# Sharing the first down-projection weight splits (chunks 3 to 5) between the scalar and vector engines, with the pool engine keeping the chunk count

A Trainium2 kernel in raw Bass, reviewed for correctness before it was run.

## The reference

~~~python
import math
import jax, jax.numpy as jnp
from jax import lax
import numpy as np
D_MODEL = 1024
BATCH = 1
SEQ = 1024
DEPTH = 1
DEC_BATCH = 1
DEC_SEQ = 32
PAST_LEN = 128
CHUNK = 64
Q_BLOCK = 128
RET_HEADS = 4
RET_DK = 128
RET_DV = 256
DA_HEADS = 4
DA_DK = 128
DA_DV = 256
D_FF = 2816
CONV_W = 3
PLE_DIM = 256
ROPE_THETA = 10000.0
EPS = 1e-6
RET_QK = RET_HEADS * RET_DK
RET_V = RET_HEADS * RET_DV
DA_QK = DA_HEADS * 2 * DA_DK
DA_V = DA_HEADS * DA_DV
IN_WIDTHS = (RET_QK, RET_QK, RET_V, RET_V, DA_QK, DA_QK, DA_V, D_MODEL, D_MODEL)
D_IN = sum(IN_WIDTHS)
SPLIT_IDX = [int(v) for v in np.cumsum(IN_WIDTHS)[:-1]]
kernel_name = 'hybrid_retention_diffattn_stream_step'
def rms_norm(x, g=None):
    xf = x.astype(jnp.float32)
    y = xf * lax.rsqrt(jnp.mean(xf * xf, axis=-1, keepdims=True) + EPS)
    if g is not None:
        y = y * g.astype(jnp.float32)
    return y.astype(x.dtype)
def rope(x, pos):
    d = x.shape[-1]
    inv = ROPE_THETA ** (-jnp.arange(0, d, 2, dtype=jnp.float32) / d)
    ang = pos.astype(jnp.float32)[:, None] * inv[None, :]
    ang = jnp.concatenate([ang, ang], axis=-1)
    shape = (1, pos.shape[0]) + (1,) * (x.ndim - 3) + (d,)
    cos = jnp.cos(ang).reshape(shape)
    sin = jnp.sin(ang).reshape(shape)
    xf = x.astype(jnp.float32)
    rot = jnp.concatenate([-xf[..., d // 2:], xf[..., :d // 2]], axis=-1)
    return (xf * cos + rot * sin).astype(x.dtype)
def ret_log_gamma():
    return jnp.log(1.0 - jnp.exp2(-5.0 - jnp.arange(RET_HEADS, dtype=jnp.float32)))
def retention_chunk(q, k, v, S, log_g):
    C = q.shape[1]
    idx = jnp.arange(C, dtype=jnp.float32)
    diff = idx[:, None] - idx[None, :]
    decay = jnp.where(diff >= 0, jnp.exp(log_g[:, None, None] * jnp.maximum(diff, 0.0)), 0.0)
    scores = jnp.einsum('bihd,bjhd->bhij', q, k) * decay[None]
    intra = jnp.einsum('bhij,bjhe->bihe', scores, v)
    q_decay = jnp.exp((idx + 1.0)[:, None] * log_g[None, :])
    inter = jnp.einsum('bihd,bhde->bihe', q, S) * q_decay[None, :, :, None]
    k_decay = jnp.exp((C - 1.0 - idx)[:, None] * log_g[None, :])
    S_new = jnp.exp(C * log_g)[None, :, None, None] * S + jnp.einsum('bjhd,bjhe->bhde', k * k_decay[None, :, :, None], v)
    return intra + inter, S_new
def retention_prompt(q, k, v, log_g):
    B, S = q.shape[:2]
    n = S // CHUNK
    def to_chunks(t):
        return t.reshape((B, n, CHUNK) + t.shape[2:]).transpose(1, 0, 2, 3, 4)
    def step(state, xs):
        qc, kc, vc = xs
        o, state = retention_chunk(qc, kc, vc, state, log_g)
        return state, o
    S0 = jnp.zeros((B, RET_HEADS, RET_DK, RET_DV), jnp.float32)
    S_fin, o = lax.scan(step, S0, (to_chunks(q), to_chunks(k), to_chunks(v)))
    o = o.transpose(1, 0, 2, 3, 4).reshape(B, S, RET_HEADS, RET_DV)
    return o, S_fin
def diff_core(q, k, v, mask, lam):
    s = jnp.einsum('bqhmd,bkhmd->bhmqk', q, k, preferred_element_type=jnp.float32) * (DA_DK ** -0.5)
    if mask is not None:
        s = jnp.where(mask, s, jnp.finfo(jnp.float32).min)
    p = jax.nn.softmax(s, axis=-1)
    a = p[:, :, 0] - lam * p[:, :, 1]
    return jnp.einsum('bhqk,bkhe->bqhe', a.astype(v.dtype), v)
def diff_attn_prompt(q, k, v, lam):
    B, S = q.shape[:2]
    nb = S // Q_BLOCK
    qb = q.reshape(B, nb, Q_BLOCK, DA_HEADS, 2, DA_DK).transpose(1, 0, 2, 3, 4, 5)
    k_chunk = jnp.arange(S) // CHUNK
    def one_block(args):
        qi, bi = args
        q_chunk = (bi * Q_BLOCK + jnp.arange(Q_BLOCK)) // CHUNK
        mask = k_chunk[None, :] <= q_chunk[:, None]
        return diff_core(qi, k, v, mask, lam)
    o = lax.map(one_block, (qb, jnp.arange(nb)))
    return o.transpose(1, 0, 2, 3, 4).reshape(B, S, DA_HEADS, DA_DV)
def layer(x, ple, pos, past, lp, layer_idx):
    B, T, _ = x.shape
    h = rms_norm(x, lp['g_mix'])
    z = h @ lp['w_in']
    rq, rk, rv, rg, dq, dk, dv, ga, gb = jnp.split(z, SPLIT_IDX, axis=-1)
    log_g = ret_log_gamma()
    rq = rope(rq.reshape(B, T, RET_HEADS, RET_DK), pos).astype(jnp.float32)
    rk = (rope(rk.reshape(B, T, RET_HEADS, RET_DK), pos) * (RET_DK ** -0.5)).astype(jnp.float32)
    rv = rv.reshape(B, T, RET_HEADS, RET_DV).astype(jnp.float32)
    if past is None:
        o_r, S_new = retention_prompt(rq, rk, rv, log_g)
    else:
        o_r, S_new = retention_chunk(rq, rk, rv, past[2].astype(jnp.float32), log_g)
    o_r = rms_norm(o_r).astype(x.dtype).reshape(B, T, RET_V) * jax.nn.silu(rg)
    branch_a = o_r @ lp['w_ret_br']
    lam_init = 0.8 - 0.6 * math.exp(-0.3 * layer_idx)
    lam = (jnp.exp(jnp.sum(lp['lam_q1'].astype(jnp.float32) * lp['lam_k1'].astype(jnp.float32)))
           - jnp.exp(jnp.sum(lp['lam_q2'].astype(jnp.float32) * lp['lam_k2'].astype(jnp.float32))) + lam_init)
    dq = rope(rms_norm(dq.reshape(B, T, DA_HEADS, 2, DA_DK), lp['g_qn']), pos)
    dk = rope(rms_norm(dk.reshape(B, T, DA_HEADS, 2, DA_DK), lp['g_kn']), pos)
    dv = dv.reshape(B, T, DA_HEADS, DA_DV)
    if past is None:
        o_d = diff_attn_prompt(dq, dk, dv, lam)
    else:
        k_all = jnp.concatenate([past[0].astype(dk.dtype), dk], axis=1)
        v_all = jnp.concatenate([past[1].astype(dv.dtype), dv], axis=1)
        o_d = diff_core(dq, k_all, v_all, None, lam)
    o_d = (rms_norm(o_d, lp['g_dnorm']) * (1.0 - lam_init)).reshape(B, T, DA_V)
    branch_b = o_d @ lp['w_da_br']
    m = jax.nn.sigmoid(ga) * branch_a + jax.nn.sigmoid(gb) * branch_b
    x = x + m @ lp['w_out']
    u = rms_norm(x, lp['g_ffn']) @ lp['w_up']
    buf = jnp.zeros((B, CONV_W - 1, 2 * D_FF), u.dtype) if past is None else past[3].astype(u.dtype)
    u_full = jnp.concatenate([buf, u], axis=1)
    cw = lp['conv_w']
    c = sum(cw[j] * u_full[:, j:j + T] for j in range(CONV_W)) + lp['conv_b']
    cg, cv = jnp.split(c, 2, axis=-1)
    x = x + (jax.nn.silu(cg) * cv) @ lp['w_down']
    conv_new = u_full[:, -(CONV_W - 1):]
    x = x + jax.nn.sigmoid(rms_norm(x, lp['g_ple']) @ lp['w_ple_gate']) * (ple @ lp['w_ple'])
    return x, (dk, dv, S_new, conv_new)
def setup_inputs(seed: int = 0) -> dict:
    key = jax.random.key(seed)
    ks = iter(jax.random.split(key, 32))
    def nrm(shape, scale):
        return jax.random.normal(next(ks), shape, jnp.float32) * scale
    def gain(shape):
        return 1.0 + nrm(shape, 0.02)
    return {
        'x_prompt': nrm((BATCH, SEQ, D_MODEL), 1.0),
        'x_sample': nrm((DEC_BATCH, DEC_SEQ, D_MODEL), 1.0),
        'cache_k': nrm((DEPTH, DEC_BATCH, PAST_LEN, DA_HEADS, 2, DA_DK), 1.0),
        'cache_v': nrm((DEPTH, DEC_BATCH, PAST_LEN, DA_HEADS, DA_DV), 1.0),
        'state_ret': nrm((DEPTH, DEC_BATCH, RET_HEADS, RET_DK, RET_DV), 0.3),
        'state_conv': nrm((DEPTH, DEC_BATCH, CONV_W - 1, 2 * D_FF), 1.0),
        'p_prompt': nrm((DEPTH, BATCH, SEQ, PLE_DIM), 1.0),
        'p_sample': nrm((DEPTH, DEC_BATCH, DEC_SEQ, PLE_DIM), 1.0),
        'g_mix': gain((DEPTH, D_MODEL)),
        'w_in': nrm((DEPTH, D_MODEL, D_IN), D_MODEL ** -0.5),
        'g_qn': gain((DEPTH, DA_DK)),
        'g_kn': gain((DEPTH, DA_DK)),
        'lam_q1': nrm((DEPTH, DA_DK), 0.1),
        'lam_k1': nrm((DEPTH, DA_DK), 0.1),
        'lam_q2': nrm((DEPTH, DA_DK), 0.1),
        'lam_k2': nrm((DEPTH, DA_DK), 0.1),
        'g_dnorm': gain((DEPTH, DA_DV)),
        'w_ret_br': nrm((DEPTH, RET_V, D_MODEL), RET_V ** -0.5),
        'w_da_br': nrm((DEPTH, DA_V, D_MODEL), DA_V ** -0.5),
        'w_out': nrm((DEPTH, D_MODEL, D_MODEL), D_MODEL ** -0.5),
        'g_ffn': gain((DEPTH, D_MODEL)),
        'w_up': nrm((DEPTH, D_MODEL, 2 * D_FF), D_MODEL ** -0.5),
        'conv_w': nrm((DEPTH, CONV_W, 2 * D_FF), CONV_W ** -0.5),
        'conv_b': nrm((DEPTH, 2 * D_FF), 0.02),
        'w_down': nrm((DEPTH, D_FF, D_MODEL), D_FF ** -0.5),
        'g_ple': gain((DEPTH, D_MODEL)),
        'w_ple_gate': nrm((DEPTH, D_MODEL, D_MODEL), D_MODEL ** -0.5),
        'w_ple': nrm((DEPTH, PLE_DIM, D_MODEL), PLE_DIM ** -0.5),
    }
def reference(x_prompt, x_sample, cache_k, cache_v, state_ret, state_conv, p_prompt, p_sample,
              g_mix, w_in, g_qn, g_kn, lam_q1, lam_k1, lam_q2, lam_k2, g_dnorm, w_ret_br, w_da_br,
              w_out, g_ffn, w_up, conv_w, conv_b, w_down, g_ple, w_ple_gate, w_ple):
    pos_p = jnp.arange(x_prompt.shape[1])
    pos_s = PAST_LEN + jnp.arange(x_sample.shape[1])
    yp, ys = x_prompt, x_sample
    kp, ks_, vp, vs, rp, rs, cp, cs = [], [], [], [], [], [], [], []
    for i in range(DEPTH):
        lp = dict(g_mix=g_mix[i], w_in=w_in[i], g_qn=g_qn[i], g_kn=g_kn[i], lam_q1=lam_q1[i],
                  lam_k1=lam_k1[i], lam_q2=lam_q2[i], lam_k2=lam_k2[i], g_dnorm=g_dnorm[i],
                  w_ret_br=w_ret_br[i], w_da_br=w_da_br[i], w_out=w_out[i], g_ffn=g_ffn[i],
                  w_up=w_up[i], conv_w=conv_w[i], conv_b=conv_b[i], w_down=w_down[i],
                  g_ple=g_ple[i], w_ple_gate=w_ple_gate[i], w_ple=w_ple[i])
        yp, (k1, v1, s1, c1) = layer(yp, p_prompt[i], pos_p, None, lp, i)
        ys, (k2, v2, s2, c2) = layer(ys, p_sample[i], pos_s,
                                     (cache_k[i], cache_v[i], state_ret[i], state_conv[i]), lp, i)
        kp.append(k1); ks_.append(k2); vp.append(v1); vs.append(v2)
        rp.append(s1); rs.append(s2); cp.append(c1); cs.append(c2)
    return (yp, ys, jnp.stack(kp), jnp.stack(ks_), jnp.stack(vp), jnp.stack(vs),
            jnp.stack(rp), jnp.stack(rs), jnp.stack(cp), jnp.stack(cs))
_drawn_inputs = setup_inputs
def setup_inputs(seed=0):
    import zlib
    import numpy as np
    out = dict(_drawn_inputs(seed))
    spreads = {}
    factors = {'g_qn': 6.474, 'g_dnorm': 6.877, 'g_ffn': 2.92, 'conv_b': 4.584, 'g_ple': 8.0}
    for name, (base, spread) in spreads.items():
        noise = np.random.default_rng([zlib.crc32(name.encode()), seed]).standard_normal(out[name].shape)
        drawn = base * np.exp(spread * noise) if base else spread * noise
        out[name] = __import__('jax').numpy.asarray(drawn.astype(out[name].dtype))
    for name, factor in factors.items():
        out[name] = (out[name] * factor).astype(out[name].dtype)
    return out
~~~

## The kernel before

This version passed the check below.

Parts that the change does not touch are left out, as marked.

~~~python
import math
from contextlib import ExitStack
import concourse.bass as bass
from concourse import mybir
F32 = mybir.dt.float32
F32R = mybir.dt.float32r
ALU = mybir.AluOpType
ACT = mybir.ActivationFunctionType
AX_X = mybir.AxisListType.X
P = 128
D = 1024
KT = D // P
NP = 1024
NS = 32
NT = NP + NS
PAST = 128
TILES = NP // P + 1
LAST = TILES - 1
THIRD = NT // 3
HEADS = 4
DK, DV = 128, 256
FF = 2816
FT = FF // P
GAP = 2
UW = NT + 2 * GAP
CW = UW - GAP
EPS = 1e-6
LAM_INIT = 0.8 - 0.6 * math.exp(-0.3 * 0)
MASKED = -1e30
SLOTS = 8
RAW = 4
C_RQ, C_RK, C_RV, C_RG, C_DQ, C_DK, C_DV, C_GA = 0, 512, 1024, 2048, 3072, 4096, 5120, 6144
GATES = 24
FIRST = 15
U_RET = FIRST
U_DIFF = U_RET + 4 * HEADS
U_BRIDGE = U_DIFF + 3
U_B = U_DIFF + 1 + 8 * HEADS
U_UP = U_B + 24
PLAIN = 2
BILINEAR = FT - PLAIN
U_DOWN = U_UP + 2 * PLAIN
U_PLE = U_DOWN + 3 * 24
A_DIFF = FIRST + 1
A_UP = A_DIFF
A_PLE = A_UP + 2 * PLAIN
RET_TILES = HEADS * TILES
PERIOD = TILES + 3
DIFF_STEPS = (HEADS - 1) * PERIOD + TILES + 5
EARLY = 3
PA_SLOT, PB_SLOT = 0, 4
BRIDGE_SLOT = 3
DIFF_GATE_SLOTS = (3, 7)
GATE_BANKS = (3, 2, 0, 1, 3, 2)
L_B1 = TILES
L_B2 = L_B1
L_FFN = L_B2 + 48
H_DOWN = L_FFN + 24
H_PLE = H_DOWN + 3 * FT
# ... lines 60 to 62 left out
def fill_at(step, lag):
    h, k = divmod(step - lag - TILES, PERIOD)
    return (h, k) if 0 <= h < HEADS and k < 3 else None
def freed(i, n):
    return n if i == 0 else n - 1
L_DOWN = L_FFN + 24
L_PLE = L_DOWN + 3 * FT
PG_SLOTS = (4, 5, 2)
PLE_SLOTS = (3, 8)
DOWN_SLOTS = (4, 5, 6, 0, 7, 1, 2, 3)
HALF = NT // 2
QUARTER = HALF // 2
KH = KT // 2
RAW_HALVES = 6
NEEDS = {"P1": ("V1", "Y11"), "P2": ("V2", "Y21"), "P3": ("S4", "Y22"), "P4": ("G2", "T4"),
         "P5": ("S1", "T1"), "P6": ("S2", "T2"), "P7": ("S3", "T3")}
ORDER = ("P1", "P6", "P7", "P4", "P5", "P2", "P3")
SUMS = ("U1", "U2", "G first", "V kept", "G second", "V first", "V second")
RAW_ORDER = ("V1", "G1", "G2", "V2")
ROUNDED = ("V1", "G2", "V2", "S2", "S3", "S1", "S4")
PREPARED = ("-V1", "S1", "S2", "S3", "S4", "-S2", "-S3", "-G2", "-S1", "-V2", "-S4")
HID_GROUPS = (0, 3, 7, 11, 16, FT - 1, FT)
CHUNKS, RING = 36, 6
GATE_PIECES = 4
SQ_DOWN, SSQ_DOWN = 24, 21
HC = 2 * P + 4
def rows(i):
    return P if i < LAST else NS
def products_done(p, name):
    return 7 * p + ORDER.index(name) + 1
def added(p, name):
    return 7 * p + SUMS.index(name) + 1
def prepared(p, name):
    return 11 * p + PREPARED.index(name) + 1
def rounded(p, name):
    return 7 * p + ROUNDED.index(name) + 1
def kernel_program(nc, t):
    with ExitStack() as ctx:
        def sb(name, shape, dt=F32):
            return ctx.enter_context(nc.sbuf_tensor(name, shape, dt))
        def sem(name):
            return ctx.enter_context(nc.semaphore(name))
        def dram(name, shape):
            return nc.dram_tensor(name, shape, F32, kind="Internal").ap()
        w_raw_at = -(-nc.sbuf_base // 32) * 32
        w_raw = sb("w_raw", [P, RAW, 8 * P])
        w_hi = sb("w_hi", [P, SLOTS, 8 * P], F32R)
        w_lo_at = -(-nc.sbuf_base // 32) * 32
        w_lo = sb("w_lo", [P, SLOTS, 8 * P], F32R)
        w_hi_at = w_raw_at + 4 * RAW * 8 * P
        w_all = nc.alloc_sbuf_tensor_at("w_all", [P, 2 * SLOTS * 8 * P], F32R, offset=w_hi_at)
        w_sum = nc.alloc_sbuf_tensor_at("w_sum", [P, 2 * SLOTS * 8 * P], F32, offset=w_hi_at)
        raw_half = nc.alloc_sbuf_tensor_at("raw_half", [P, RAW_HALVES, KH * P], F32, offset=w_raw_at)
        t_left = nc.alloc_sbuf_tensor_at("t_left", [P, 8 * P + 2 * 8 * P], F32R, offset=w_raw_at + 4 * 3 * 8 * P)
        x_late = nc.alloc_sbuf_tensor_at("x_late", [P, 4, D], F32, offset=w_lo_at + 4 * 4 * 8 * P)
        a_hi = sb("a_hi", [P, KT * NT], F32R)
# ... lines 119 to 139 left out
        ps = ctx.enter_context(nc.psum_tensor("ps", [P, 8, 512], F32))
# ... lines 141 to 159 left out
        def gate_done(m):
            return A_PLE + (m + 1 if m < 2 else 4 * m - 1)
        def gate_unit(m):
            return m if m < 2 else m + 2
        def ple_done(m):
# ... lines 165 to 167 left out
        def acc(n):
            b = 3 * (n % 2)
            return ps[:, b:b + 3, 0:THIRD]
        def wk(w, slot, k):
            return w[:, slot, k * P:(k + 1) * P]
        xin = scr[:, 0:5 * D].rearrange("p (b n) -> p b n", b=5)
# ... lines 174 to 190 left out
        class Carve:
            def __init__(self, tensor, words):
                self.tensor, self.words, self.at = tensor, words, 0
            def take(self, n):
# ... lines 195 to 265 left out
        S = {n: sem(n) for n in names.split()}
# ... lines 267 to 292 left out
        def done(eng, name, n):
            sem_name, base = later[name]
            eng.wait_ge(S[sem_name], base + n)
        def signal(instruction, name, n=1):
            instruction.then_inc(S[later[name][0]], n)
        def half_landed(eng, q):
# ... lines 299 to 305 left out
        def lo_half(p, product, tensor=None):
            at = 9 * 8 * P + (7 * (1 - p % 2) + ORDER.index(product)) * KH * P
            return (w_all if tensor is None else tensor)[:, at:at + KH * P]
        def hi_at(s):
            return 0 if s == 7 else 3 * 8 * P if s == 8 else (2 + s) * 8 * P
        def lo_at(s):
            return 8 * P if s == 7 else 15 * 8 * P if s == 8 else (9 + s) * 8 * P
        def down_slot(j):
            return DOWN_SLOTS[j % SLOTS]
        def t1_hi(kk, c):
# ... lines 316 to 372 left out
        def product(m):
            return spare(m % 2)
        def down_words(j):
            return 8 * P if j % 3 < 2 else (FT - 16) * P
        def third_of(v, c):
# ... lines 378 to 408 left out
        def _(sp):
# ... lines 410 to 412 left out
            def weights(before, j, src, wait=True):
                if wait:
                    sp.wait_ge(S["w_split"], before + (j - 3))
                dst = w_raw[:, j % RAW, 0:src.shape[1] * src.shape[2]]
                sp.dma_start(dst.rearrange("p (k c) -> p k c", k=src.shape[1]), src).then_inc(w_landed[j % RAW], 16)
            def first_weights(j):
                weights(0, j, w_in[:, :, C_RG + j * P:C_RG + (j + 1) * P], wait=False)
# ... lines 420 to 464 left out
            def load_half(p, name):
                n = RAW_ORDER.index(name)
                q, c, k0 = 4 * p + n, (0 if name[0] == "G" else FF) + (PLAIN + p) * P, KH * (name[1] == "2")
                if q < RAW_HALVES:
                    sp.wait_ge(S["w_split"], U_UP + q // 2 + 1)
                    sp.wait_ge(S["piece_free"], 2 * (CHUNKS - RING + q + 1))
                elif n < 2:
# ... lines 472 to 519 left out
        def _(pool):
            def split(before, j, slot, words=8 * P, others=0):
                landed = (before + (j - j % RAW)) * 4 + 16
                pool.wait_ge(w_landed[j % RAW], landed)
                pool.sem_inc(S["w_begun"], 1)
                raw = w_raw[:, j % RAW, 0:words]
# ... lines 526 to 529 left out
                pool.tensor_scalar(hi, raw, 1.0, 0.0, ALU.mult, ALU.add).then_inc(S["w_hi_done"], 1)
                pool.wait_ge(S["w_hi_done"], before + (j + 1 - others))
                pool.tensor_tensor(lo, raw, hi.bitcast(F32), ALU.subtract).then_inc(S["w_split"], 1)
            for j in range(8):
                if j:
# ... lines 535 to 569 left out
                    else:
                        pool.wait_ge(S["acc_done"], A_DIFF)
                    split(0, unit + 6 + j, DIFF_GATE_SLOTS[j])
            for j in range(8):
                if j == 0:
                    pool.wait_ge(S["pa_done"], HEADS * TILES)
                    pool.wait_ge(S["a_done"], HEADS * TILES - 1)
                if j in DIFF_GATE_SLOTS:
                    wait_piece(pool, HEADS - 1, 4 + (j == DIFF_GATE_SLOTS[1]), S["gate_part"])
                if j == PB_SLOT:
                    pool.wait_ge(S["pb_done"], HEADS * TILES)
                split(U_B, j, j)
            for b in range(1, 3):
                for j in range(8):
                    pool.wait_ge(S["piece_done"], 24 * b - 8 + j + 1)
                    split(0, U_B + 8 * b + j, j)
            for j in range(4):
                pool.wait_ge(S["piece_done"], 64 + j + 1)
                split(U_UP, j, j)
            final = BILINEAR - 1
            for j in range(8):
                name = {3: "P6", 4: "P5", 5: "P5", 6: "P2", 7: "P3"}.get(j)
                done(pool, "product_done", products_done(final, name) if name else products_done(final - 1, "P3"))
                if j == 6:
                    pool.wait_ge(S["lo_done"], L_DOWN + FT - 1)
                split(U_DOWN, j, down_slot(j), words=down_words(j))
            def down_lo(before, j):
                slot, words = down_slot(j), down_words(j)
                pool.wait_ge(S["down_hi"], before + (j - 7))
                pool.tensor_tensor(w_all[:, lo_at(slot):lo_at(slot) + words], w_raw[:, j % RAW, 0:words],
                                   w_all[:, hi_at(slot):hi_at(slot) + words].bitcast(F32),
                                   ALU.subtract).then_inc(S["w_split"], 1)
            for j in range(8, 24):
                down_lo(0, j)
            with pool.Fori(1, 3) as third:
                for j in range(24):
                    down_lo(third * 24, j)
            for m in range(2):
                pool.wait_ge(S["down_done"], 22 + m)
                split(U_PLE, m, PG_SLOTS[m], others=64)
            pool.wait_ge(S["lo_done"], L_PLE + 3 * KT)
            pool.wait_ge(S["down_done"], 24)
            for j in range(2):
                split(U_PLE, 2 + j, PLE_SLOTS[j], others=64)
            for m in range(2, 8):
                if m > 2:
                    pool.wait_ge(S["acc_done"], gate_done(m - 3))
                split(U_PLE, gate_unit(m), PG_SLOTS[m % 3], others=64)
        @block.tensor
        def _(pe):
            def three(out, lhs, rhs, start, stop):
                pe.matmul(out, lhs[0], rhs[0], start=start, stop=False)
                pe.matmul(out, lhs[0], rhs[1], start=False, stop=False)
                return pe.matmul(out, lhs[1], rhs[0], start=False, stop=stop)
            def bank_piece(n, slot, k, c):
                at = slice(k * NT + c * THIRD, k * NT + (c + 1) * THIRD)
                return three(acc(n)[:, c, :], (wk(w_hi, slot, k), wk(w_lo, slot, k)),
                             (a_hi[:, at], a_lo[:, at]), k == 0, k == KT - 1)
            def feature_tile(n, slot, release=False):
                for k in range(KT):
                    for c in range(3):
                        last = bank_piece(n, slot, k, c)
                    if release and k < KT - 1:
                        last.then_inc(S["a_used"], 1)
                return last
            def up_pair(sums):
                for c in range(3):
                    for m in range(2):
                        if c == 0:
                            pe.wait_ge(S["w_split"], U_UP + m + 1)
                        pe.wait_ge(S["piece_free"], 67 + c + 3 * m)
                        for k in range(KT):
# ... lines 642 to 666 left out
            def first_gate(n, c, k0=0, k1=KT):
                if c == 0 and k0 == 0:
                    pe.wait_ge(S["w_split"], n + 1)
                pe.wait_ge(S["lo_done"], 3 * (c + 1))
                if n == 1 and c:
# ... lines 672 to 689 left out
            half = KT // 2
            pe.wait_ge(S["w_split"], 1)
            pe.wait_ge(S["hi_done"], 3)
            first_passes(0, ((w_hi, a_hi), (w_lo, a_hi)), k1=half)
# ... lines 694 to 706 left out
            def gate_tile(j):
                pe.wait_ge(S["w_split"], j + 1)
                pe.wait_ge(S["acc_free"], j - 1)
                feature_tile(j, j % SLOTS).then_inc(S["acc_done"], 1)
# ... lines 711 to 726 left out
            for j in range(5, FIRST - 1):
                gate_tile(j)
            def gate_third(bank, slot, c, k0=0, k1=KT):
                for k in range(k0, k1):
                    at = slice(k * NT + c * THIRD, k * NT + (c + 1) * THIRD)
# ... lines 732 to 749 left out
            j = FIRST - 1
            pe.wait_ge(S["w_split"], j + 1)
            pe.wait_ge(S["acc_free"], j - 1)
            for c in range(3):
                gate_third(c, j % SLOTS, c).then_inc(S["acc_done" if c == 2 else "gate_part"], 1)
            for s in range(RET_TILES + 4):
                n = s
                if n < RET_TILES:
                    h, i = divmod(n, TILES)
                    if i == 0:
                        pe.wait_ge(S["w_split"], U_RET + 4 * h + 4)
                    if n >= 3:
                        pe.wait_ge(S["rope_done"], 2 * (n - 2))
# ... lines 763 to 766 left out
                    if n == LAST:
                        pe.wait_ge(S["x_ev"], TILES + len(pairs) * 2)
                    project(n % 3, i, 4 * (h % 2), 4 * (h % 2) + 4).then_inc(S["ret_proj"], 1)
                c = s - RET_TILES
                if 0 <= c < 3:
                    if c == 0:
                        pe.wait_ge(S["w_split"], U_BRIDGE + 1)
                    pe.wait_ge(S["v_done"], RET_TILES - 2 + c)
                    pe.wait_ge(S["rope_done"], 2 * (RET_TILES - 2 + c))
# ... lines 776 to 816 left out
                if n == RET_TILES - 1:
                    pe.wait_ge(S["w_split"], U_DIFF + 3)
                    pe.wait_ge(S["gate_ev"], GATE_PIECES - 1)
                    project(0, 0, PA_SLOT, PA_SLOT + 3, k1=EARLY)
# ... lines 821 to 829 left out
            def gate_half(h, k0):
                if k0 == 0:
                    pe.wait_ge(S["w_split"], 8 * h + (U_DIFF + 8))
                    pe.wait_ge(S["d_rope"], 2 * (h * TILES + TILES - 1))
                    pe.wait_ge(S["d_v"], h * TILES + TILES - 1)
                return gate_third(GATE_BANKS[0], DIFF_GATE_SLOTS[0], 0, k0, k0 + KT // 2)
            def gate_fill(h, n):
                if n < 2:
                    pe.wait_ge(S["w_split"], 8 * h + (U_DIFF + 8 + n))
                if n < 2:
                    pe.wait_ge(S["d_rope"], 2 * (h * TILES + TILES - 1))
# ... lines 841 to 891 left out
            def branch_piece(p):
                b, c, m = p // 24, p // 8 % 3, p % 8
                if c == 0:
                    pe.wait_ge(S["w_split"], U_B + 8 * b + m + 1)
                bank_clear(p)
                if m == 0 and b == 0:
# ... lines 898 to 909 left out
            for s in range(DIFF_STEPS):
                now, turned, scored, weighed, normed = (tile_at(s, lag) for lag in range(5))
                fill = fill_at(s, 0)
                if now and now[2]:
                    h, i, n = now
                    if i == 0:
                        pe.wait_ge(S["w_split"], 8 * h + (U_DIFF + 4))
                        wait_piece(pe, h - 1, 2, S["gate_ev"])
                    if i == 1:
# ... lines 919 to 980 left out
                if now:
                    h, i, n = now
                    if i == 0:
                        pe.wait_ge(S["w_split"], 8 * h + (U_DIFF + 7))
                        if h:
                            wait_piece(pe, h - 1, 3, S["gate_ev"])
# ... lines 987 to 1023 left out
            for half in range(2):
                pe.wait_ge(S["w_split"], U_UP + 2 + half + 1)
                pe.wait_ge(S["acc_free"], A_UP + half + 1)
                feature_tile(half, 2 + half).then_inc(S["acc_done"], 1)
# ... lines 1028 to 1072 left out
            with pe.Fori(0, 3) as third:
                pe.wait_ge(S["down_free"], third * 8 + 2)
                for k in range(FT):
                    if k % 8 == 0:
                        pe.wait_ge(S["w_split"], third * 24 + (U_DOWN + 3 + k // 8 + 1))
                    pe.wait_ge(S["lo_done"], third * FT + (L_DOWN + k + 1))
                    for m in range(2):
# ... lines 1080 to 1083 left out
                for m in range(2, 8):
                    pe.wait_ge(S["down_free"], third * 8 + (m + 1))
                    for k in range(FT):
                        if k % 8 == 0:
                            pe.wait_ge(S["w_split"], third * 24 + (U_DOWN + 3 * m + k // 8 + 1))
                        last = down_piece(m, k)
                        if m == 7 and k < FT - 1:
                            last.then_inc(S["hid_used"], 1)
                    last.then_inc(S["down_done"], 1)
            def out_rows(m):
                for part, (i0, i1) in enumerate(((0, 4), (4, 8), (8, 9))):
                    if part < 2 and m:
                        pe.wait_ge(S["y_ev"], 3 * m - 2 + part)
                    for i in range(i0, i1):
# ... lines 1098 to 1101 left out
                        elif i in (0, 2, 5):
                            pe.wait_ge(S["y_done"], m + 1 + (0, 2, 5).index(i))
                        last = pe.transpose(ps[0:r, row_bank(m, part), (i % 4) * P:(i % 4 + 1) * P],
                                            x(m)[:, i * P:i * P + r], ident[:, :])
# ... lines 1106 to 1176 left out
            gate_piece3(1, 2, k0=4).then_inc(S["acc_done"], 1)
            pe.wait_ge(S["w_split"], U_PLE + 4)
            pe.wait_ge(S["ple_lo"], 5)
            ple_product(0)
# ... lines 1181 to 1194 left out
        def _(act):
# ... lines 1196 to 1199 left out
            def x_hi(i):
                at = slice(i * P, i * P + rows(i))
                act.wait_ge(S["pre_done"], i + 1)
                act.activation(a_hi_k[:, :, at], a_pre_k[:, :, at], ACT.Copy).then_inc(S["hi_done"], 1)
            def x_copy(i):
                act.copy(full_k[:, :, i * P:i * P + rows(i)], x_block(i)).then_inc(S["x_ev"], 1)
# ... lines 1206 to 1244 left out
            for j, k0 in enumerate(pair_k0):
                n = pair_at[j][1]
                for m, part in enumerate((a_hi_k, a_lo_k)):
                    act.activation(pairs[j][:, :, m, :], part[:, k0:k0 + n, NP:NT].bitcast(F32), ACT.Copy).then_inc(S["x_ev"], 1)
            def head_loads(h):
                b = h % 2
# ... lines 1251 to 1261 left out
            for s in range(RET_TILES + 6):
# ... lines 1263 to 1321 left out
                if 0 <= n < RET_TILES:
# ... lines 1323 to 1325 left out
                    if n >= 1:
                        act.wait_ge(S["ot_lo"], n)
                        act.wait_ge(S["ot_hst"], 16 * n)
                    act.activation(o_hi[:, :, 0:r], o_t[:, b, :, 0:r], ACT.Copy).then_inc(S["ot_hi"], 1)
                    act.wait_ge(S["ot_hi"], n + 1)
                    act.dma_start(oa_d[0, 2 * h:2 * h + 2, :, i * P:i * P + r].rearrange("m p n -> p m n"),
# ... lines 1332 to 1347 left out
            def operand_hi(c):
                act.wait_ge(op_in[c], 48)
                for k in range(KT):
                    act.activation(third_of(ahi(k), c), third_of(apre(k), c), ACT.Copy).then_inc(S["hi_done"], 1)
            def chunk_load(q):
                b, c, m = q // 12, q // 4 % 3, 2 * (q % 4)
# ... lines 1354 to 1516 left out
            def normed_hi(c, k):
                done(act, "y_norm", KT * c + k + 1)
                act.activation(third_of(ahi(k), c), third_of(x(k), c), ACT.Copy).then_inc(S["hi_done"], 1)
            def x_store(c, m):
                act.dma_start(x2_d[m][:, c * THIRD:(c + 1) * THIRD], third_of(x(m), c)).then_inc(x_out[c], 16)
            for third9 in range(9):
# ... lines 1523 to 1536 left out
                if 4 <= third9 <= 6:
                    for k in range(KT):
                        act.wait_ge(S["x_add"], 8 * (third9 - 4) + k + 1)
                        act.activation(third_of(ahi(k), third9 - 4), third_of(x(k), third9 - 4), ACT.Copy).then_inc(S["hi_done"], 1)
                if b < 2:
                    act.wait_ge(S["piece_free"], 8 * third9 + 4)
# ... lines 1543 to 1624 left out
            def t_rounded(name):
                done(act, "t_sum", 3 if name == "T2" else 1 if name == "T1" else 2 if name == "T3" else 4)
                if name == "T2":
                    act.wait_ge(S["w_split"], U_UP + 4)
                    act.wait_ge(S["acc_done"], A_UP + 2)
                    out = t_left[:, 0:KH * HALF].rearrange("p (k n) -> p k n", k=KH)
                    last = act.activation(out, block_of(full, KH, 1), ACT.Copy)
                elif name == "T1":
                    act.wait_ge(S["acc_done"], A_UP + 2)
                    src = block_of(full, 0, 0)
                    act.activation(t_left[:, KH * HALF:5 * HALF], src[:, 0, :], ACT.Copy)
                    act.activation(t1_hi(1, 0), src[:, 1, 0:QUARTER], ACT.Copy)
                    act.activation(t1_hi(1, 1), src[:, 1, QUARTER:HALF], ACT.Copy)
                    last = act.activation(t_row[:, 0:2 * HALF].rearrange("p (k n) -> p k n", k=2), src[:, 2:4, :], ACT.Copy)
                elif name == "T3":
                    act.wait_ge(S["acc_done"], A_UP + 4)
                    last = act.activation(block_of(a_hi, 0, 1), block_of(full, 0, 1), ACT.Copy)
                else:
                    act.wait_ge(S["acc_done"], A_UP + 4)
                    last = act.activation(block_of(a_lo, 0, 1), block_of(full, KH, 0), ACT.Copy)
                signal(last, "t_hi")
            def hi_of_hidden(g, third):
                act.wait_ge(hid_in[g], third * 16 + (32 if g == 0 else 16))
                for k in range(*hid_group(g)):
                    cut = slice(k * THIRD, (k + 1) * THIRD)
                    act.activation(a_hi[:, cut], a_pre[:, cut], ACT.Copy).then_inc(S["hi_done"], 1)
            evict_plain(0, 0)
            first_tap(0, 0)
            evict_plain(0, 1)
            t_rounded("T2")
            t_rounded("T1")
            for name in ROUNDED[:3]:
                round_weights(0, name)
            silu_of(0)
            first_tap(0, 1)
            for name in ROUNDED[3:]:
                round_weights(0, name)
            store_hidden(0)
            evict_plain(1, 0)
            first_tap(1, 0)
            evict_plain(1, 1)
            t_rounded("T3")
            t_rounded("T4")
            for p in range(BILINEAR):
                g = PLAIN + p
                first_tap(g - 1, 1)
                silu_of(g - 1)
                kept_product(p)
                if p < BILINEAR - 1:
                    for name in ROUNDED[:3]:
                        round_weights(p + 1, name)
                store_hidden(g - 1)
                if p < BILINEAR - 1:
                    for name in ROUNDED[3:]:
                        round_weights(p + 1, name)
                else:
                    done(act, "product_done", products_done(p, "P4"))
                    for group in range(3):
                        act.wait_ge(S["hid_st"], 32 * hid_group(group)[1])
                        load_hidden(act, group, 0)
                    for group in range(2):
                        hi_of_hidden(group, 0)
                first_tap(g, 0)
            hi_of_hidden(2, 0)
            silu_of(FT - 1)
            hi_of_hidden(3, 0)
            first_tap(FT - 1, 1)
            hi_of_hidden(4, 0)
            store_hidden(FT - 1)
            act.wait_ge(S["hid_st"], 32 * FT)
            load_hidden(act, 5, 0)
            hi_of_hidden(5, 0)
            act.dma_start(ple_in[:, 0:LAST, :], t["p_prompt"][0, 0].rearrange("(i p) c -> p i c", p=P)).then_inc(S["ple_in"], 16)
            act.dma_start(ple_in[0:NS, LAST, :], t["p_sample"][0, 0]).then_inc(S["ple_in"], 16)
            def square_of_third(third, m):
                act.wait_ge(S["down_free"], third * 8 + (9 + m))
                cut = bass.ds(third * THIRD, THIRD)
                if m >= 2:
                    act.wait_ge(S["ssq_done"], third * 7 + (SSQ_DOWN + m - 1))
                act.activation(row(1, THIRD) if m else row(0)[:, cut], x(m)[:, cut],
                               ACT.Square).then_inc(S["sq_done"], 1)
            def weights_hi(third, m, following):
                for j in range(3 * m + 8, 3 * m + 11):
                    if j < 24 or following:
                        slot, words = down_slot(j), down_words(j)
                        act.wait_ge(S["down_done"], third * 8 + (m + 1))
                        act.wait_ge(w_landed[j % RAW], (third * 24 + (U_DOWN + j - j % RAW)) * 4 + 16)
                        act.activation(w_all[:, hi_at(slot):hi_at(slot) + words], w_raw[:, j % RAW, 0:words],
                                       ACT.Copy).then_inc(S["down_hi"], 1)
            def down_third(third, following):
                for m in range(7):
# ... lines 1716 to 1740 left out
            def ple_hi_part(b):
                act.wait_ge(S["down_done"], 24)
                act.wait_ge(S["ple_tr"], b + 1)
                act.activation(ple_part(ple_hi, b), ple_block(b), ACT.Copy).then_inc(S["ple_hi"], 1)
            act.wait_ge(S["down_done"], 24)
            act.wait_ge(S["down_free"], 8 * 4)
# ... lines 1747 to 1791 left out
        def _(dve):
# ... lines 1793 to 1805 left out
            def x_lo_part(i):
                at = slice(i * P, i * P + rows(i))
                dve.wait_ge(S["hi_done"], i + 1)
                dve.tensor_tensor(a_lo_k[:, :, at], a_pre_k[:, :, at], a_hi_k[:, :, at].bitcast(F32),
                                  ALU.subtract).then_inc(S["lo_done"], 1)
            for i in range(3):
                pre(i)
# ... lines 1813 to 1857 left out
            dve.wait_ge(S["lam_e"], 1)
            dve.scalar_tensor_tensor(neg_lam, lamt[:, 7:8], LAM_INIT, lamt[:, 6:7], ALU.subtract, ALU.subtract).then_inc(S["g_scaled"], 1)
            dve.wait_ge(S["head_const"], 4 * 16)
            dve.tensor_scalar(gqk[:, 0, :], gqk[:, 0, :], DK ** -0.5, None, ALU.mult).then_inc(S["g_scaled"], 1)
# ... lines 1862 to 1875 left out
            def operand_lo(t):
                for k in range(KT):
                    dve.wait_ge(S["hi_done"], L_B2 + 8 * t + k + 1)
                    dve.tensor_tensor(third_of(alo(k), t % 3), third_of(apre(k), t % 3),
                                      third_of(ahi(k), t % 3).bitcast(F32), ALU.subtract).then_inc(S["lo_done"], 1)
            def rotate(src, i, b, groups, prods, before_p, done):
                r, ti = rows(i), i if i < LAST else PAST // P
# ... lines 1883 to 1891 left out
                out = qk[0:r, b, 0:groups * P].rearrange("p (g s c) -> p g s c", g=groups, s=2)
                dve.tensor_tensor(out[:, :, 0, :], x4[:, :, 0, :], bb[:, :, 0, :], ALU.subtract).then_inc(done, 1)
                dve.tensor_tensor(out[:, :, 1, :], x4[:, :, 1, :], bb[:, :, 1, :], ALU.add).then_inc(done, 1)
            for s in range(RET_TILES + 5):
                n = s - 5
                if 0 <= n < RET_TILES:
                    r, b = rows(n % TILES), n % 2
                    dve.wait_ge(S["ot_hi"], n + 1)
                    dve.tensor_tensor(o_t[:, b, :, 0:r].bitcast(F32R), o_t[:, b, :, 0:r], o_hi[:, :, 0:r].bitcast(F32),
                                      ALU.subtract).then_inc(S["ot_lo"], 1)
                c = s - RET_TILES - 1
                if 0 <= c < 3:
# ... lines 1904 to 2132 left out
            def normed_lo(c, k):
                dve.wait_ge(S["hi_done"], L_FFN + c * KT + k + 1)
                dve.tensor_tensor(third_of(alo(k), c), third_of(x(k), c),
                                  third_of(ahi(k), c).bitcast(F32), ALU.subtract).then_inc(S["lo_done"], 1)
            def x_lo(t, k):
                dve.wait_ge(S["hi_done"], L_B2 + 8 * t + k + 1)
                dve.tensor_tensor(third_of(alo(k), t % 3), third_of(x(k), t % 3), third_of(ahi(k), t % 3).bitcast(F32),
                                  ALU.subtract).then_inc(S["lo_done"], 1)
            def chunk_scaled(q):
                if q < 24 and is_scaled(q):
# ... lines 2143 to 2261 left out
                    "G first": (first_half(u_g), shifted(u_g), "P4", "U2"),
                    "V kept": (shifted(u_v), shifted(u_v), "P5", "U2"),
                    "V first": (first_half(u_v), v_of(p), "P2", None)}[name]
                if name == "U1":
                    done(dve, "sums_copied", p + 1)
                    done(dve, "tap_done", 2 * g)
                    dve.wait_ge(S["conv_t"], 4 * g)
                if after:
                    done(dve, "sums_added", added(p, after))
                done(dve, "product_done", products_done(p, other))
                signal(dve.tensor_tensor(out, one, sums_of(p, other), ALU.add), "sums_added")
            def add_last(p, name):
                u, other, after = (u_g, "P5", "V kept") if name == "G second" else (u_v, "P3", "V first")
                done(dve, "sums_added", added(p, after))
                done(dve, "product_done", products_done(p, other))
                b, at, n = sums_of(p, other), 2 * GAP + HALF, QUARTER - NS
                dve.tensor_tensor(u[:, at - GAP:at - GAP + QUARTER], u[:, at:at + QUARTER], b[:, 0, :], ALU.add).then_inc(S["q_moved"], 1)
                dve.tensor_tensor(u[:, UW - NS:UW], u[:, UW - NS:UW], b[:, 1, n:QUARTER], ALU.add)
                dve.wait_ge(S["q_moved"], 2 * p + (1 if name == "G second" else 2))
                signal(dve.tensor_tensor(u[:, at - GAP + QUARTER:at - GAP + QUARTER + n],
                                         u[:, at + QUARTER:at + QUARTER + n], b[:, 1, 0:n], ALU.add), "sums_added")
            def lo_of_hidden(g, third):
                for k in range(*hid_group(g)):
                    cut = slice(k * THIRD, (k + 1) * THIRD)
                    dve.wait_ge(S["hi_done"], third * FT + (H_DOWN + k + 1))
                    dve.tensor_tensor(a_lo[:, cut], a_pre[:, cut], a_hi[:, cut].bitcast(F32),
                                      ALU.subtract).then_inc(S["lo_done"], 1)
            t_sums()
            conv(0, 0)
            t_low("T2")
            t_low("T1")
            prepare(0, PREPARED[:5])
            conv(0, 1)
            hidden(0)
            prepare(0, PREPARED[5:10])
            conv(1, 0)
            t_low("T3")
            t_low("T4")
            for p in range(BILINEAR):
                g = PLAIN + p
                more = p < BILINEAR - 1
                if p:
                    add_last(p - 1, "V second")
                prepare(p, PREPARED[10:])
                conv(g - 1, 1)
                hidden(g - 1)
                add_sum(p, "U1")
                if more:
                    prepare(p + 1, PREPARED[:2])
                add_sum(p, "U2")
                if more:
                    prepare(p + 1, PREPARED[2:5])
                add_sum(p, "G first")
                if more:
                    prepare(p + 1, PREPARED[5:8])
                add_sum(p, "V kept")
                add_last(p, "G second")
                if more:
                    prepare(p + 1, PREPARED[8:10])
                else:
                    for group in range(2):
                        lo_of_hidden(group, 0)
                conv(g, 0)
                add_sum(p, "V first")
            lo_of_hidden(2, 0)
            add_last(BILINEAR - 1, "V second")
            lo_of_hidden(3, 0)
            conv(FT - 1, 1)
            hidden(FT - 1)
            for group in range(4, 6):
                lo_of_hidden(group, 0)
            def down_sum(third, m):
                cut = bass.ds(third * THIRD, THIRD)
                if m == 0 and third == 0:
                    done(dve, "x_first_back", 16)
                if m == 0 and third == 1:
                    done(dve, "x_back", 32)
                dve.wait_ge(S["down_done"], third * 8 + (m + 1))
                dve.tensor_tensor(x(m)[:, cut], x(m)[:, cut], ps[:, (m + 6) % 8, 0:THIRD], ALU.add).then_inc(S["down_free"], 1)
            def down_squares(third, m):
                add_squares(row(0)[:, bass.ds(third * THIRD, THIRD)], row(1, THIRD),
                            third * 8 + (SQ_DOWN + m + 1), third * 7 + (SSQ_DOWN + m - 1))
            def down_third(third, following):
# ... lines 2345 to 2360 left out
            def gated_lo(c, k):
                dve.wait_ge(S["hi_done"], H_PLE + c * KT + k + 1)
                dve.scalar_tensor_tensor(part3(a_lo, c, k), third_of(x(k), c), cols[:, 16 + k:17 + k],
                                         part3(a_hi, c, k).bitcast(F32), ALU.mult, ALU.subtract).then_inc(S["lo_done"], 1)
            def ple_lo_part(b):
                dve.wait_ge(S["ple_hi"], b + 1)
                dve.tensor_tensor(ple_part(ple_lo, b), ple_block(b), ple_part(ple_hi, b).bitcast(F32),
                                  ALU.subtract).then_inc(S["ple_lo"], 1)
            for third in range(2):
                down_third(third, True)
# ... lines 2371 to 2415 left out
INPUTS = ["x_prompt", "x_sample", "cache_k", "cache_v", "state_ret", "state_conv", "p_prompt", "p_sample",
          "g_mix", "w_in", "g_qn", "g_kn", "lam_q1", "lam_k1", "lam_q2", "lam_k2", "g_dnorm", "w_ret_br",
          "w_da_br", "w_out", "g_ffn", "w_up", "conv_w", "conv_b", "w_down", "g_ple", "w_ple_gate", "w_ple"]
OUTPUTS = [("y_prompt", (1, NP, D)), ("y_sample", (1, NS, D)),
# ... lines 2420 to 2444 left out
def kernel(**inputs):
# ... lines 2446 to 2451 left out
    t = {n: nc.dram_tensor(n, a.shape, F32, kind="ExternalInput").ap() for n, a in arrays.items()}
    for n, shape in OUTPUTS:
        t[n] = nc.dram_tensor(n, shape, F32, kind="ExternalOutput").ap()
# ... lines 2455 to 2458 left out
~~~

## The change

At the end of the bilinear up-projection, the pool engine alone splits the first eight down-projection weight chunks into high and low parts. The change moves chunks 3, 4 and 5 off it: the scalar engine rounds the high part in `shared_hi` and the vector engine subtracts for the low part in `shared_lo`. Both are placed in gaps of the last bilinear trip. The pool engine only waits for the finished low part and steps `w_split`, so every consumer keeps its thresholds, and the `w_hi_done` offsets are lowered by three. Rounding of hidden group 1 moves behind the last gate tap to make room.

~~~diff
--- before.py
+++ after.py
@@ -80,8 +80,9 @@
 SUMS = ("U1", "U2", "G first", "V kept", "G second", "V first", "V second")
 RAW_ORDER = ("V1", "G1", "G2", "V2")
 ROUNDED = ("V1", "G2", "V2", "S2", "S3", "S1", "S4")
 PREPARED = ("-V1", "S1", "S2", "S3", "S4", "-S2", "-S3", "-G2", "-S1", "-V2", "-S4")
+DOWN_SHARED = (3, 4, 5)
 HID_GROUPS = (0, 3, 7, 11, 16, FT - 1, FT)
 CHUNKS, RING = 36, 6
 GATE_PIECES = 4
 SQ_DOWN, SSQ_DOWN = 24, 21
@@ -93,8 +94,10 @@
 def added(p, name):
     return 7 * p + SUMS.index(name) + 1
 def prepared(p, name):
     return 11 * p + PREPARED.index(name) + 1
+def shared_done(j, each):
+    return each * BILINEAR + DOWN_SHARED.index(j) + 1
 def rounded(p, name):
     return 7 * p + ROUNDED.index(name) + 1
 def kernel_program(nc, t):
     with ExitStack() as ctx:
@@ -587,13 +590,17 @@
                 pool.wait_ge(S["piece_done"], 64 + j + 1)
                 split(U_UP, j, j)
             final = BILINEAR - 1
             for j in range(8):
-                name = {3: "P6", 4: "P5", 5: "P5", 6: "P2", 7: "P3"}.get(j)
+                if j in DOWN_SHARED:
+                    done(pool, "w_prepared", shared_done(j, 11))
+                    pool.sem_inc(S["w_split"], 1)
+                    continue
+                name = {6: "P2", 7: "P3"}.get(j)
                 done(pool, "product_done", products_done(final, name) if name else products_done(final - 1, "P3"))
                 if j == 6:
                     pool.wait_ge(S["lo_done"], L_DOWN + FT - 1)
-                split(U_DOWN, j, down_slot(j), words=down_words(j))
+                split(U_DOWN, j, down_slot(j), words=down_words(j), others=len(DOWN_SHARED) if j > 5 else 0)
             def down_lo(before, j):
                 slot, words = down_slot(j), down_words(j)
                 pool.wait_ge(S["down_hi"], before + (j - 7))
                 pool.tensor_tensor(w_all[:, lo_at(slot):lo_at(slot) + words], w_raw[:, j % RAW, 0:words],
@@ -605,17 +612,17 @@
                 for j in range(24):
                     down_lo(third * 24, j)
             for m in range(2):
                 pool.wait_ge(S["down_done"], 22 + m)
-                split(U_PLE, m, PG_SLOTS[m], others=64)
+                split(U_PLE, m, PG_SLOTS[m], others=64 + len(DOWN_SHARED))
             pool.wait_ge(S["lo_done"], L_PLE + 3 * KT)
             pool.wait_ge(S["down_done"], 24)
             for j in range(2):
-                split(U_PLE, 2 + j, PLE_SLOTS[j], others=64)
+                split(U_PLE, 2 + j, PLE_SLOTS[j], others=64 + len(DOWN_SHARED))
             for m in range(2, 8):
                 if m > 2:
                     pool.wait_ge(S["acc_done"], gate_done(m - 3))
-                split(U_PLE, gate_unit(m), PG_SLOTS[m % 3], others=64)
+                split(U_PLE, gate_unit(m), PG_SLOTS[m % 3], others=64 + len(DOWN_SHARED))
         @block.tensor
         def _(pe):
             def three(out, lhs, rhs, start, stop):
                 pe.matmul(out, lhs[0], rhs[0], start=start, stop=False)
@@ -1642,8 +1649,13 @@
                 else:
                     act.wait_ge(S["acc_done"], A_UP + 4)
                     last = act.activation(block_of(a_lo, 0, 1), block_of(full, KH, 0), ACT.Copy)
                 signal(last, "t_hi")
+            def shared_hi(j):
+                done(act, "product_done", products_done(BILINEAR - 1, {3: "P6", 4: "P5", 5: "P4"}[j]))
+                act.wait_ge(w_landed[j % RAW], (U_DOWN + j - j % RAW) * 4 + 16)
+                at, words = hi_at(down_slot(j)), down_words(j)
+                signal(act.activation(w_all[:, at:at + words], w_raw[:, j % RAW, 0:words], ACT.Copy), "w_rounded")
             def hi_of_hidden(g, third):
                 act.wait_ge(hid_in[g], third * 16 + (32 if g == 0 else 16))
                 for k in range(*hid_group(g)):
                     cut = slice(k * THIRD, (k + 1) * THIRD)
@@ -1677,15 +1689,18 @@
                 if p < BILINEAR - 1:
                     for name in ROUNDED[3:]:
                         round_weights(p + 1, name)
                 else:
+                    shared_hi(3)
                     done(act, "product_done", products_done(p, "P4"))
                     for group in range(3):
                         act.wait_ge(S["hid_st"], 32 * hid_group(group)[1])
                         load_hidden(act, group, 0)
-                    for group in range(2):
-                        hi_of_hidden(group, 0)
+                    shared_hi(4)
+                    hi_of_hidden(0, 0)
                 first_tap(g, 0)
+            hi_of_hidden(1, 0)
+            shared_hi(5)
             hi_of_hidden(2, 0)
             silu_of(FT - 1)
             hi_of_hidden(3, 0)
             first_tap(FT - 1, 1)
@@ -2279,8 +2294,14 @@
                 dve.tensor_tensor(u[:, UW - NS:UW], u[:, UW - NS:UW], b[:, 1, n:QUARTER], ALU.add)
                 dve.wait_ge(S["q_moved"], 2 * p + (1 if name == "G second" else 2))
                 signal(dve.tensor_tensor(u[:, at - GAP + QUARTER:at - GAP + QUARTER + n],
                                          u[:, at + QUARTER:at + QUARTER + n], b[:, 1, 0:n], ALU.add), "sums_added")
+            def shared_lo(j):
+                slot, words = down_slot(j), down_words(j)
+                done(dve, "w_rounded", shared_done(j, 7))
+                signal(dve.tensor_tensor(w_all[:, lo_at(slot):lo_at(slot) + words], w_raw[:, j % RAW, 0:words],
+                                         w_all[:, hi_at(slot):hi_at(slot) + words].bitcast(F32), ALU.subtract),
+                       "w_prepared")
             def lo_of_hidden(g, third):
                 for k in range(*hid_group(g)):
                     cut = slice(k * THIRD, (k + 1) * THIRD)
                     dve.wait_ge(S["hi_done"], third * FT + (H_DOWN + k + 1))
@@ -2310,18 +2331,22 @@
                     prepare(p + 1, PREPARED[:2])
                 add_sum(p, "U2")
                 if more:
                     prepare(p + 1, PREPARED[2:5])
+                else:
+                    shared_lo(3)
                 add_sum(p, "G first")
                 if more:
                     prepare(p + 1, PREPARED[5:8])
                 add_sum(p, "V kept")
                 add_last(p, "G second")
                 if more:
                     prepare(p + 1, PREPARED[8:10])
                 else:
-                    for group in range(2):
-                        lo_of_hidden(group, 0)
+                    shared_lo(4)
+                    lo_of_hidden(0, 0)
+                    lo_of_hidden(1, 0)
+                    shared_lo(5)
                 conv(g, 0)
                 add_sum(p, "V first")
             lo_of_hidden(2, 0)
             add_last(BILINEAR - 1, "V second")
~~~

## The check

The check is the build for the chip, then a run in the instruction-level simulator with its race detector on. The run must end, and the outputs must be finite and agree with the reference within bounds. The ways it can end:

A. it passes
B. a data race: two accesses to the same memory (SBUF, PSUM or DRAM) that nothing orders, a PSUM bank conflict among them
C. a semaphore race: a wait that different increments can meet, or an increment or clear that is not ordered with a wait and can change what the wait sees
D. deadlock or hang: instructions wait on each other for ever, whether the build finds the cycle, the simulator stops, or the run times out
E. NaN or inf turns up in an output or on the way
F. wrong values: finite, but they differ from the reference by more than the check allows
G. a read of memory that was never written or still holds another tile's data, or an access out of bounds
H. the build refuses the kernel: no space, an operand or instruction that the hardware rules do not allow, or a check of the builder such as low-precision accumulation
I. the chip stops the program with an error

## The review, before the run

**Counts.** `U_UP` = 88 and `U_DOWN` = 92, with `BILINEAR` = 20.
- `w_rounded` stands at 140 before the last trip, since `round_weights` runs one trip ahead. The new signals are 141 to 143, matching `shared_done(j, 7)`.
- `w_prepared` stands at 220 after `prepare(p, PREPARED[10:])`. The new signals are 221 to 223, matching `shared_done(j, 11)`.
- `w_hi_done` for j = 6 must reach 92 + 7 − 3 = 96, and chunks 0, 1, 2 and 6 supply four. At the PLE splits, 64 + 3 is right.
- `w_split` still gains one per chunk.
- The landing threshold in `shared_hi` equals the one in `split`.

**Storage.** `DOWN_SLOTS` gives these blocks of 8·P words:

| Chunk | High block | Low block |
|---|---|---|
| 3 | 2 | 9 |
| 4 | 0 | 1 |
| 5 | 3 | 10 |

- The last trip is odd, so `lo_half` places P1 and P6 in block 9, and P7 and P4 in block 10. The waits on P6 and P4 cover them. The high-half layout is not shown but appears parallel.
- Blocks 0 and 1 hold the tail of `t_left` (T2 and T1), and P5 covers them. Raw slot 3 is also `t_left`, and its loader is unchanged.
- The low writes inherit these orders through `w_rounded`.
- Loads 7, 8 and 9 reuse raw slots 3, 0 and 1 only at `w_split` 96, 97 and 98.

**Deadlock.**
- `shared_lo(3)` follows U1 and U2, and ACT reaches `shared_hi(3)` after `kept_product` and `store_hidden`. Neither needs later DVE work.
- `first_tap(g, 0)` presumably needs "G second", which DVE adds before `shared_lo(4)`.
- `hi_done` and `lo_done` keep their order in k.
- Two places are not visible: the SP queue around loads 3 to 5, and any waiter on `w_begun`, which now gets three fewer increments.

**Types and numerics.** The ACT Copy into F32R and the DVE subtract into F32R have the forms that `weights_hi` and `lo_of_hidden` already use. Widths come from `down_words`, 768 for chunk 5. No operand is new in kind.

**Least trusted: who produces the 95th count of `w_split`.** Chunk 2 ends in

`pool.tensor_tensor(lo, raw, hi.bitcast(F32), ALU.subtract).then_inc(S["w_split"], 1)`

That increment fires when the engine instruction completes. The next pool commands are `done(pool, "w_prepared", shared_done(j, 11))` and `pool.sem_inc(S["w_split"], 1)`. Both are semaphore operations with no engine work. The Trainium skill's "PSUM — Partial Sum Buffer" says semaphore operations run on the sequencer, which waits for earlier engine instructions to be dispatched and not to complete.

Pool never waits for its own chunk-2 subtract. `w_hi_done` proves only that the high part is done. The `w_prepared` chain does not supply the order either. It runs from P6 and load 3 to `shared_hi(3)` and then `shared_lo(3)`. Load 3 waits for `w_split` at 92, load 4 for 93 and load 5 for 94. None needs chunk 2's low part, which is count 95.

So the increments of chunk 2's subtract and chunk 3's `sem_inc` are unordered, and a threshold lies between them. In `weights(U_DOWN, 6, ...)`, SP waits for 92 + 3 = 95. Either increment can meet it. If the `sem_inc` does, load 6 overwrites raw slot 2 while the pool subtract still reads it.

Threshold 96 has the same weakness: the `sem_inc` for chunks 3 and 4 could supply counts 95 and 96, letting PE start before chunk 2's low part exists. Timing probably keeps the order right in a real run, but no code line does. A pool wait for `w_split` at `U_DOWN + 3` before the first `sem_inc` would close it.

The old code had no such mix: each `w_split` increment there came from a pool subtract, and `sem_inc` touched only `w_begun`. The code elsewhere waits even for same-engine hazards, as with `q_moved` in `add_last`, which suggests a strict checker. If the simulator treats `sem_inc` as retiring in order behind the subtract, the version passes.

Chances: A 35, B 8, C 44, D 8, E 1, F 2, G 1, H 1, I 0.

Forecast: C.

## The result

The version failed with a semaphore race.

~~~text
SemaphoreRace: SP (I-520) waits for semaphore $138 w_split >= 95, which can be met by Pool (I-1255) (incremented it to 95) and also by Pool (I-1257) (incremented it to 96): on hardware the wait may pass after either.
~~~

## The repair

A later version passed the same check. Against the failing version:

~~~diff
--- before.py
+++ after.py
@@ -587,18 +587,19 @@
                     pool.wait_ge(S["piece_done"], 24 * b - 8 + j + 1)
                     split(0, U_B + 8 * b + j, j)
             for j in range(4):
                 pool.wait_ge(S["piece_done"], 64 + j + 1)
                 split(U_UP, j, j)
             final = BILINEAR - 1
             for j in range(8):
                 if j in DOWN_SHARED:
                     done(pool, "w_prepared", shared_done(j, 11))
+                    pool.wait_ge(S["w_split"], U_DOWN + j)
                     pool.sem_inc(S["w_split"], 1)
                     continue
                 name = {6: "P2", 7: "P3"}.get(j)
                 done(pool, "product_done", products_done(final, name) if name else products_done(final - 1, "P3"))
                 if j == 6:
                     pool.wait_ge(S["lo_done"], L_DOWN + FT - 1)
                 split(U_DOWN, j, down_slot(j), words=down_words(j), others=len(DOWN_SHARED) if j > 5 else 0)
             def down_lo(before, j):
                 slot, words = down_slot(j), down_words(j)
~~~

## Why

**The fault.** Chunk 2's subtract and chunk 3's bare increment both raise `w_split`, nothing orders the two, and a threshold lies between them.

Chunk 2 still goes through `split`, which ends in

`pool.tensor_tensor(lo, raw, hi.bitcast(F32), ALU.subtract).then_inc(S["w_split"], 1)`

That increment fires when the subtract completes. For chunk 3 the pool then runs only

`done(pool, "w_prepared", shared_done(j, 11))`
`pool.sem_inc(S["w_split"], 1)`

Both are semaphore operations, so neither waits for the pool's own subtract. The only visible wait inside `split` that concerns its own work is on `w_hi_done`, and that proves the high part only. The `w_prepared` chain runs through `shared_hi(3)` and `shared_lo(3)`. `shared_hi(3)` waits for product P6 and for load 3. Load 3 needs `w_split` at 92, while chunk 2's low part is count 95.

**The arithmetic.** `U_DOWN` is 92, so chunks 0, 1 and 2 bring `w_split` to 93, 94 and 95, and chunk 3's `sem_inc` brings it to 96.

In `weights`, SP waits for `before + (j - 3)`. For `before` = 92 and j = 6 that is 95, the threshold in the message. The call itself is in a part left out, but no other visible use of `weights` gives 95.

From 94, either increment alone reaches 95. The message's increment to 95 fits chunk 2's subtract, and its increment to 96 fits chunk 3's `sem_inc`. Their numbers, I-1255 and I-1257, leave room for the one wait between them.

Load 6 targets raw slot 6 % 4 = 2, which chunk 2's subtract is reading. A wait met by the wrong increment therefore frees a buffer still in use.

**Other thresholds.** With chunk 2 outstanding, the three `sem_inc`s can lift the count from 94 to at most 97. Loads 7 and 8 wait for 96 and 97, and they reuse the raw slots of chunks 3 and 4, which are done by then. In the first pass, PE's waits for 96 and 97 cover chunks 0 and 3, then 1 and 4. PE needs chunk 2 only at 98, which cannot be reached without it. Load 6 at 95 is the harmful case.

**The repair.** The one added line is

`pool.wait_ge(S["w_split"], U_DOWN + j)`

For j = 3 it holds the pool until `w_split` is 95. At that point in pool order only chunk 2's subtract can supply count 95, so the `sem_inc` now always follows it. SP's wait for 95 then has one possible source.

This is a cure and not a silencing. Raw slot 2 is released only after its last reader has completed, and the count again means that chunks have finished in order.

For j = 4 and 5 the same line waits for 96 and 97, counts the pool's own preceding `sem_inc` has just supplied. Those two waits appear redundant for ordering. A version with only the j = 3 wait was not run. The repair has no other lines.

**Not settled.** The message reports that the wait is ambiguous, not that load 6 overtook the subtract. The visible code does not show how far apart the two increments would fall in time.

## On a chip

It could do harm on a chip: if the `sem_inc` ran before chunk 2's subtract completed, SP could start load 6 into raw slot 2 while the subtract still read it, giving a wrong low part with no error. This rests on the code and on the Trainium skill's "PSUM — Partial Sum Buffer", which says a sequencer-only instruction waits only for earlier engine instructions to be dispatched. How likely the timing is, nothing shown settles, since the `sem_inc` also waits for a product of the last trip.

## The review in hindsight

The review was right. The deciding step was to ask what orders the pool's two kinds of increment: "Pool never waits for its own chunk-2 subtract." It then traced the `w_prepared` chain back to load 3 at 92, found that it did not need count 95, and matched 95 to the wait for load 6. The repair it proposed, a pool wait at `U_DOWN + 3` before the first `sem_inc`, is the j = 3 case of the line that later passed.

One imprecision is in the remark that threshold 96 "has the same weakness", with PE starting before chunk 2's low part exists. The count could be met that way, but no wrong data would follow. The first PE wait covers chunks 0 and 3, and PE reads chunk 2 only after 98, which the three `sem_inc`s cannot reach while chunk 2 is outstanding. Counting 94 + 3 = 97 would have shown that load 6 was the only harmful place in the visible code.

## What to carry to other kernels

When work moves from one engine to another but the old engine keeps stepping the shared counter, check what orders its bare `sem_inc` after its own last engine instruction on that counter. A completion increment fires when the instruction finishes, while a sequencer increment can run once that instruction has been dispatched. For every wait threshold, list which increments could supply that count, and ask which buffer is released if the later one comes first. A wait on the counter's own previous value before the `sem_inc` restored the order here.
